# A change to a kernel

A Trainium2 kernel in raw Bass. Each change is traced through the code before it is run; then its result is given, and at the end why.

## The inputs

From the reference program:

~~~python
D_MODEL = 1024
BATCH = 1
SEQ = 512
DEPTH = 1
DEC_BATCH = 8
DEC_SEQ = 4
PAST_LEN = 2048
PAGE_SIZE = 128
HEAD_DIM = 64
NSA_HEADS = 8
NSA_KV_HEADS = 2
NSA_REP = NSA_HEADS // NSA_KV_HEADS
CMP_STRIDE = 16
CMP_BLOCK = 2 * CMP_STRIDE
CMP_HIDDEN = 2 * HEAD_DIM
SEL_BLOCK = 64
SEL_TOPN = 16
NSA_WINDOW = 512
NSA_QBLOCK = 64
DIL_HEADS = 4
DIL_CONFIGS = ((128, 1), (512, 4), (2048, 16))
N_DIL = 3
DIL_QBLOCK = 128
ROPE_THETA = 500000.0
ROPE_DIM = HEAD_DIM // 4
N_GROUPS = 4
EXPERTS_PER_GROUP = 8
N_EXPERTS = N_GROUPS * EXPERTS_PER_GROUP
EXPERT_TOPK = 2
EXPERT_FF = 256
MOE_BLOCK = 128
RMS_EPS = 1e-6
NSA_Q_DIM = NSA_HEADS * HEAD_DIM
NSA_KV_DIM = NSA_KV_HEADS * HEAD_DIM
DIL_DIM = DIL_HEADS * HEAD_DIM
SPLIT_POINTS = (NSA_Q_DIM,
                NSA_Q_DIM + 6 * NSA_KV_DIM,
                NSA_Q_DIM + 6 * NSA_KV_DIM + 3 * NSA_HEADS,
                NSA_Q_DIM + 6 * NSA_KV_DIM + 3 * NSA_HEADS + 3 * N_DIL * DIL_DIM)
~~~

The reference program's inputs, by name, type and shape:

~~~text
x_prompt: float32 [1, 512, 1024]
x_sample: float32 [8, 4, 1024]
cache_nsa_paged: float32 [1, 160, 128, 4, 2, 64]
cache_nsa_win: float32 [1, 8, 512, 2, 2, 64]
cache_dil_w128: float32 [1, 8, 128, 2, 4, 64]
cache_dil_w512: float32 [1, 8, 512, 2, 4, 64]
cache_dil_w2048: float32 [1, 8, 2048, 2, 4, 64]
page_table: int32 [8, 16]
norm_mix: float32 [1, 1024]
w_in: float32 [1, 1024, 5656]
cmp_pe_k: float32 [1, 32, 64]
cmp_w1_k: float32 [1, 2048, 128]
cmp_w2_k: float32 [1, 128, 64]
cmp_pe_v: float32 [1, 32, 64]
cmp_w1_v: float32 [1, 2048, 128]
cmp_w2_v: float32 [1, 128, 64]
w_branch_nsa: float32 [1, 512, 1024]
w_branch_dil: float32 [1, 256, 1024]
w_out: float32 [1, 1024, 1024]
norm_ffn: float32 [1, 1024]
router_grp_w: float32 [1, 1024, 4]
router_grp_b: float32 [1, 4]
router_exp_w: float32 [1, 1024, 32]
router_exp_b: float32 [1, 32]
expert_w_up: float32 [1, 32, 1024, 512]
expert_w_down: float32 [1, 32, 256, 1024]
norm_final: float32 [1024]
~~~

## The kernel

This version passes the check below. Parts that the changes do not touch are left out, as marked.

~~~python
import concourse.bass as bass
from concourse import mybir
from contextlib import ExitStack
import numpy as np
F32, I32, BF16 = mybir.dt.float32, mybir.dt.int32, mybir.dt.bfloat16
ALU, ACT, AX = mybir.AluOpType, mybir.ActivationFunctionType, mybir.AxisListType
P = 128
D = 1024
KD = D // P
TP, BS, SS = 512, 8, 4
TS = BS * SS
T = TP + TS
NT = TP // P
ROWS = [P] * NT + [TS]
HD, NH, KVH, REP = 64, 8, 2, 4
DH = 4
PAST, PAGE, NPAGE = 2048, 128, 16
STRIDE, CBLK = 16, 32
# ... lines 19 to 24 left out
C_MRG = C_DIL + 9 * DD
C_KC, C_VC, C_KS, C_VS, C_KW, C_VW = (C_KV + i * KVD for i in range(6))
WCH = C_MRG // 11
WINDOWS = (128, 512, 2048)
HALF = 8
# ... lines 30 to 32 left out
NG, EPG, NE, FF = 4, 8, 32, 256
# ... lines 34 to 63 left out
CREDIT = 1
MERGE_RING = 3
RAW = 3
class Link:
    def __init__(self, eng, sem, base=None):
        self.eng, self.sem, self.base, self.n = eng, sem, base, 0
# ... lines 70 to 78 left out
def upper_part(dve, out, src):
    return dve.tensor_copy(out, src)
def rest_part(dve, out, whole, upper):
    return dve.tensor_tensor(out, whole, upper, ALU.subtract)
def product_of_parts(pe, out, lhsT, rhs, first, last):
    a, b = lhsT, rhs
    pe.matmul(out, a[0], b[0], start=first, stop=False)
    pe.matmul(out, a[0], b[1], start=False, stop=False)
    return pe.matmul(out, a[1], b[0], start=False, stop=last)
def bc(ap, axis, shape):
    return ap.unsqueeze(axis).to_broadcast(shape)
class Program:
# ... lines 91 to 94 left out
    def sb(self, ctx, name, shape, dt=F32):
        return ctx.enter_context(self.nc.sbuf_tensor(name, shape, dt))
# ... lines 97 to 100 left out
    def ps(self, ctx, name, shape):
        return ctx.enter_context(self.nc.psum_tensor(name, shape, F32))
    def sem(self, name):
        self.used.append(self.nc.alloc_semaphore(name=name))
        return self.used[-1]
# ... lines 106 to 115 left out
    def credit(self):
# ... lines 117 to 122 left out
    def norm_and_project(self, rows, gain, s_x, s_gain, hT, hT_rest, hS, w, wu, wr, s_w, beside, tables_loaded):
        nc = self.nc
        w_in = self.i["w_in"][0]
# ... lines 126 to 132 stand in the diff
            s_act = self.lsem("proj_copied_by_act")
            s_dve = self.lsem("proj_copied_by_dve")
            ms = self.sb(s, "mix_ms", [P, 2 * (NT + 1)])
            squares = rows[:, 2, 2 * D:3 * D]
            s_sq = self.sem("mix_squares_summed")
# ... lines 138 to 153 stand in the diff
                def _(sp):
                    def load(u, k):
                        sp.wait_ge(s_mm[u], (NT + 1) * k + CREDIT)
                        sp.dma_start(w[:, u, :, :], w_in[:, bass.ds((2 * k + u) * WCH, WCH)]
                                     .rearrange("(k p) c -> p k c", p=P)).then_inc(s_w[u], 16)
                    beside["on_sync"](sp)
# ... lines 160 to 167 left out
                def _(pe):
                    def chunk(u, k):
                        pe.wait_ge(s_sp, 2 * k + u + 1 + CREDIT)
# ... lines 171 to 175 left out
                            return
                        tiles_of_chunk(u, k, range(NT + 1))
                    def transposes(t):
# ... lines 179 to 185 stand in the diff
                                ins.then_inc(s_tp, 1)
                    def prompt_products(u, t, n, cs):
                        tok = slice(t * P, (t + 1) * P)
                        for c in cs:
                            ins = product_of_parts(pe, acc[:, n % 8, 0:WCH],
                                                   (hT[:, c, tok], hT_rest[:, c, tok]),
                                                   (wu[:, u, c, :], wr[u](slice(c, c + 1))), c == 0, c == KD - 1)
                        return ins
                    def tiles_of_chunk(u, k, tiles):
                        for t in tiles:
# ... lines 196 to 198 left out
                            if t < NT:
                                prompt_products(u, t, n, range(KD)).then_inc(s_mm[u], 1)
                                continue
                            for c in range(KD):
                                for j in range(4):
                                    ins = pe.matmul(acc[TS * j:TS * (j + 1), n % 8, 0:QW], hS[:, c, :],
                                                    w[:, u, c, j * QW:(j + 1) * QW], start=c == 0, stop=c == KD - 1)
                            ins.then_inc(s_mm[u], 1)
# ... lines 207 to 219 stand in the diff
                        if t + 2 <= NT:
                            transposes(t + 2)
# ... lines 222 to 227 stand in the diff
                        if n % 2 == which:
                            eng.wait_ge(s_mm[u], (NT + 1) * k + t + 1 + CREDIT)
                            if t < NT:
                                copy(rows[:, t, bass.ds((2 * k + u) * WCH, WCH)], acc[:, n % 8, 0:WCH]).then_inc(done, 1)
                                continue
                            for j in range(4):
                                ins = copy(rows[:TS, t, bass.ds((2 * k + u) * WCH + j * QW, QW)],
                                           acc[TS * j:TS * (j + 1), n % 8, 0:QW])
                            ins.then_inc(done, 1)
                @block.scalar
                def _(act):
                    def rms(t):
                        n = ROWS[t]
                        act.wait_ge(s_x[t], 16)
                        if t > 0:
                            act.wait_ge(s_sq, t)
                        act.activation(squares[:n, :], rows[:n, t, 0:D], ACT.Square, accum_out=ms[:n, t:t + 1]).then_inc(s_sq, 1)
                        act.wait_ge(s_sq, t + 1)
                        act.activation(ms[:n, t:t + 1], ms[:n, t:t + 1], ACT.Sqrt, bias=self.eps[:n, :], scale=1.0 / D).then_inc(s_rms, 1)
                    def copy_turned(t):
# ... lines 248 to 254 stand in the diff
                    for t in range(NT + 1):
                        copy_turned(t)
                        if t + 2 <= NT:
                            rms(t + 2)
                    act.wait_ge(beside["s_cast"], 2)
                    with act.Fori(0, TURNS) as i:
                        for u in range(2):
                            copies(act, 0, act.copy, s_act, u, i)
                    copies(act, 0, act.copy, s_act, 0, TURNS)
                @block.gpsimd
                def _(pool):
                    beside["on_pool"](pool)
                    pool.wait_ge(s_mm[1], NT + 1 + CREDIT)
                    self.bias_steps[0](pool)
                @block.vector
                def _(dve):
                    link = Link(dve, s_norm)
                    def norm(t):
                        n = ROWS[t]
                        dve.wait_ge(s_rms, t + 1)
                        inv = ms[:n, NT + 1 + t:NT + 2 + t]
                        link(dve.reciprocal(inv, ms[:n, t:t + 1]))
# ... lines 277 to 284 stand in the diff
                        dve.wait_ge(s_up, 2 * k + u + 1 + CREDIT)
                        for cs in ((slice(0, KD),), (slice(0, NT + 1), slice(NT + 1, KD)))[u]:
                            ins = rest_part(dve, wr[u](cs), w[:, u, cs], wu[:, u, cs])
# ... lines 288 to 296 stand in the diff
                    split_hT(NT)
                    dve.wait_ge(beside["s_cast"], 2)
                    with dve.Fori(0, TURNS) as i:
                        split(1, i)
                        copies(dve, 1, dve.tensor_copy, s_dve, 0, i)
                        split(0, i + 1)
                        copies(dve, 1, dve.tensor_copy, s_dve, 1, i)
                    for m in range(MERGE_RING):
                        self.split_merge_w(dve, m)
                    copies(dve, 1, dve.tensor_copy, s_dve, 0, TURNS)
    def load_merge_w(self, sp, m):
# ... lines 308 to 313 stand in the diff
        upper_part(dve, self.merge_w_upper[:, q], self.merge_w[:, q]).then_inc(self.s_mu, 1)
        dve.wait_ge(self.s_mu, m + 1)
        rest_part(dve, self.merge_w_rest[:, q], self.merge_w[:, q], self.merge_w_upper[:, q]).then_inc(self.s_ms, 1)
    def finish_rows(self, rows, qrot, src, kcT, vc, hT, hT_rest, sg):
        nc = self.nc
        o = self.o
        n = NCH_P
        with ExitStack() as s:
# ... lines 322 to 330 stand in the diff
            s_qc = self.lsem("q_copied")
# ... lines 332 to 340 stand in the diff
            HT = T // 2
            _, bias_pe, bias_copied, bias_read = self.bias_steps
            self.credit()
            with nc.Block() as block:
                @block.sync
                def _(sp):
                    def next_merge_w(ms):
# ... lines 348 to 358 stand in the diff
                        sp.dma_start(dst, src).then_inc(self.s_rows_out, 16)
                    for t in range(NT + 1):
                        sp.wait_ge(s_rot[0], 2 * (t + 1) + CREDIT)
                        sp.wait_ge(s_rot[1], t + 1 + CREDIT)
                        if t < NT:
                            tok = slice(t * P, (t + 1) * P)
                            put(o["nsa_rows_prompt"][0, 0, tok].rearrange("t c g d -> t (c g d)"),
                                rows[:, t, C_KC:C_KW])
                            put(o["nsa_win_prompt"][0, 0, tok].rearrange("t c g d -> t (c g d)"),
# ... lines 368 to 374 left out
                        else:
# ... lines 376 to 378 left out
                                rows[:TS, t, C_KW:C_GATE])
                            for g in range(3):
# ... lines 381 to 411 stand in the diff
                            for g in range(KVH):
# ... lines 413 to 423 stand in the diff
                        pe.matmul(kp[:, 0:n - 1], self.w2k[:, g, :], hid[:, 0, g, 0:n - 1], start=g == 0, stop=g == 1)
                    for g in range(KVH):
# ... lines 426 to 432 stand in the diff
                    def merge_sigmoid(m):
                        if m >= 2:
                            act.wait_ge(s_mst[m % 2], 16 * (m // 2))
                        for half in range(2):
                            n = 2 * m + half
                            act.wait_ge(s_mm, n + 1)
                            act.activation(sg[:, m % 2, half * HT:(half + 1) * HT], mg[n % 3][:, 0:HT], ACT.Sigmoid).then_inc(s_sg, 1)
                        act.wait_ge(s_sg, 2 * m + 2)
                        act.dma_start(self.merge_d[m], sg[:, m % 2, :]).then_inc(s_mst[m % 2], 16)
                    for t in range(NT + 1):
                        act.copy(qrot[:ROWS[t], t, :], rows[:ROWS[t], t, 0:QD]).then_inc(s_qc, 1)
# ... lines 444 to 460 stand in the diff
                def rotate(eng, which, n, t, r):
                    m, a, hh = r.shape[0], r.shape[1], r.shape[2]
# ... lines 463 to 480 left out
                def _(dve):
                    def split_merge_w(m):
                        dve.wait_ge(s_mm, 2 * (m - MERGE_RING) + 2)
                        self.split_merge_w(dve, m)
                    def rotate_dil(t):
                        rotate(dve, 1, t, t, rows[:ROWS[t], t, C_DIL:C_MRG].rearrange(
                            "p (a h d) -> p a h d", a=3, d=HD)[:, :, 0:2 * DH])
# ... lines 488 to 503 stand in the diff
                        split_merge_w(2 * t + 5)
                    for m in range(14, 2 * KD):
                        split_merge_w(m)
                @block.gpsimd
                def _(pool):
                    for t in range(NT + 1):
                        m = ROWS[t]
# ... lines 511 to 524 left out
    def first_loads(self, rows, gain, w):
        nc = self.nc
        w_in = self.i["w_in"][0]
        s_w = [self.lsem(f"w_in_loaded{u}") for u in range(2)]
        s_x = [self.sem(f"x_loaded{t}") for t in range(NT + 1)]
# ... lines 530 to 553 stand in the diff
            for c in range(8):
                sp.dma_start(self.page_rows[c:P:8, 0, :], self.i["page_table"].rearrange("b p -> p b"),
                             allow_slow_non_contiguous=True).then_inc(self.s_pages, 16)
# ... lines 557 to 570 left out
        def bias_products(pool):
            pool.memset(self.ones[:, :], 1.0).then_inc(s_ones, 1)
# ... lines 573 to 593 left out
        def cast_masks(pool):
            pool.wait_ge(s_id, 16)
            pool.wait_ge(s_m, 16)
            pool.tensor_copy(self.ident_b[:, :], self.ident[:, :]).then_inc(s_cast, 1)
            pool.tensor_copy(self.masks_b[:, :], self.masks_f).then_inc(s_cast, 1)
# ... lines 599 to 605 stand in the diff
        return self.ks[:parts, a:a + n]
    def r(self, name):
        a, n = R_AT[name]
# ... lines 609 to 612 left out
    def prompt_nsa(self, rows, qrot, kcT, vc, spare, oT):
        nc = self.nc
        NC = NCH_P - 1
# ... lines 616 to 618 left out
        EX = 3
# ... lines 620 to 623 left out
        with ExitStack() as s:
# ... lines 625 to 665 left out
            with nc.Block() as block:
# ... lines 667 to 787 left out
                def _(pool):
                    pool.memset(vcz[:, :, :], 0.0).then_inc(s_z, 1)
                    pool.memset(cx[:, :, :], 0.0).then_inc(s_z, 1)
                    for k in range(N):
                        n = step(k)[3]
                        pool.wait_ge(s_co, k + 1)
                        part = ex[:, k % EX, :, 0:n]
                        pool.tensor_tensor(part, part, bc(st[:, k % 8, 3, :], 2, [P, 2, n]), ALU.mult).then_inc(s_sc, 1)
                @block.scalar
                def _(act):
# ... lines 798 to 807 left out
                    def copy_pT(k):
# ... lines 809 to 812 left out
                        act.copy(pT[:, k % 2, 1, 0:n], PT[:, 1, 0:n]).then_inc(s_pc[1], 1)
                    def copy_q(c):
                        act.wait_ge(s_qt, c + 1)
                        act.copy(qT[:, c, 1, :], q_place[c][:, 1, :]).then_inc(s_qc[1], 1)
# ... lines 817 to 827 left out
                    for k in range(-4, N):
                        if 0 <= k + 2 < N:
                            exps(k + 2)
                        if k == -1:
                            act.wait_ge(s_cd, 1)
                            part = cx[:, :, :, 0:NC]
                            act.activation(part, part, ACT.Exp, scale=SCALE).then_inc(s_ce, 1)
                        if k >= 0:
                            copy_pT(k)
                        if k == 1:
                            act.wait_ge(s_ct, 1)
                            act.copy(pcT[:, 1], PT[:, 1, :].rearrange("p (c r) -> p c r", c=PAIRS)).then_inc(s_cc[1], 1)
                @block.vector
                def _(dve):
# ... lines 842 to 876 left out
                    def compressed_probs():
                        dve.wait_ge(s_ce, 1)
                        part = cx[:, :, :, 0:NC]
# ... lines 880 to 887 left out
                        dve.tensor_tensor(part, part, bc(cst[:, 1], 3, [P, 2, PAIRS * NT, NC]), ALU.mult).then_inc(s_cp, 1)
# ... lines 889 to 919 left out
    def prompt_dilated(self, rows, spare, oT):
# ... lines 921 to 924 left out
        EX = 5
# ... lines 926 to 931 left out
        with ExitStack() as s:
# ... lines 933 to 958 left out
            with nc.Block() as block:
# ... lines 960 to 969 left out
                def _(pool):
                    for k in range(N):
                        c, i, g, kb, n = step(k)
                        pool.wait_ge(s_co, k // 3 + 1)
                        part = ex[:, k % EX, :, 0:n]
                        pool.tensor_tensor(part, part, bc(st[:, k // 3 % 4, 4, g, :], 2, [P, 2, n]), ALU.mult).then_inc(s_sc, 1)
# ... lines 976 to 1040 left out
                def _(act):
# ... lines 1042 to 1055 left out
                    def copy_pT(k):
# ... lines 1057 to 1060 left out
                        act.copy(pT[:, k % 2, 1, 0:n], PT[:, 1, 0:n]).then_inc(s_pc[1], 1)
# ... lines 1062 to 1137 left out
    def load_cache(self, sp, kind, i, part):
        kv, done = self.sd_kv[kind], self.s_sd[part][kind]
# ... lines 1140 to 1230 left out
    def sample_dilated(self, oT):
# ... lines 1232 to 1235 left out
        with ExitStack() as s:
# ... lines 1237 to 1252 left out
            tp = [self.ps(s, f"sd_tp{b}", [P, 512]) for b in range(4)]
# ... lines 1254 to 1258 left out
            s_ev = [self.sem("sd_kT_by_dve"), self.sem("sd_kT_by_act")]
# ... lines 1260 to 1488 left out
    def gather_half(self, pool, g):
        half = self.i["cache_nsa_paged"][0].rearrange("n (c p) x g d -> (n c) (p x g d)", p=STRIDE // 2)
# ... lines 1491 to 1493 left out
    def sample_nsa(self, oT):
# ... lines 1495 to 1550 left out
        with ExitStack() as s:
# ... lines 1552 to 1573 left out
            tp = [self.ps(s, f"sn_tp{j}", [P, 512]) for j in range(4)]
            hp = [self.ps(s, f"sn_hp{j}", [P, 512]) for j in range(2)]
            ss = self.ps(s, "sn_ss", [P, 512])
            mc = self.ps(s, "sn_misc", [P, 512])
            s_wu, s_w = self.sem("cmp_w1_upper_ready"), self.sem("cmp_w1_split")
# ... lines 1579 to 1582 left out
            s_mm = self.sem("sn_unit_multiplied")
# ... lines 1584 to 2059 left out
    def mix(self, oT, x2, gain, places, wu, wd, h2T, h2, sq, lg, ms):
        nc = self.nc
        HT = T // 2
        HK = KD // 2
        QT = D // 4
# ... lines 2065 to 2068 left out
        with ExitStack() as s:
# ... lines 2070 to 2072 left out
            ps = self.ps(s, "mx_ps", [P, 8, 512])
            logits = ps[:, 3, 0:(NT + 1) * L].rearrange("p (t l) -> p t l", l=L)
            s_w = [self.sem(f"mx_branch_w_loaded{h}") for h in range(2)]
# ... lines 2076 to 2080 left out
            s_x = self.sem("mx_x_loaded")
            s_mt = self.sem("mx_residual_summed")
            s_xr = self.sem("mx_x2_ready")
            s_gain = self.sem("ffn_gain_loaded")
# ... lines 2085 to 2089 left out
            s_ev = [self.sem("ffn_hT_by_dve"), self.sem("ffn_hT_by_act")]
# ... lines 2091 to 2097 left out
            def turned(i, half):
                return ps[:, 4 + 2 * (i % 2) + half, :].rearrange("p (a r) -> p a r", a=4)
            with nc.Block() as block:
                @block.sync
                def _(sp):
# ... lines 2103 to 2117 left out
                    wr, bias = self.wr, self.router_bias
# ... lines 2119 to 2134 left out
                def _(pe):
# ... lines 2136 to 2146 left out
                    def residual(n):
                        if n >= 3:
                            pe.wait_ge(s_xr, n - 2)
                        for k in range(KD):
# ... lines 2151 to 2156 left out
                            t, half = divmod(n - 1, 2)
# ... lines 2158 to 2197 left out
                    pool.tensor_copy(self.ones_earlier[:, :], self.rs[:, R_AT["ones"][0]:R_AT["ones"][0] + 2 * P]).then_inc(self.s_rb, 1)
# ... lines 2199 to 2226 left out
                def _(dve):
# ... lines 2228 to 2241 left out
                    def add(n):
                        dve.wait_ge(s_mt, n + 1)
                        if n == 0:
                            for j in range(4):
                                part = x2[:TS, NT, j * QT:(j + 1) * QT]
# ... lines 2247 to 2249 left out
                        t, half = divmod(n - 1, 2)
                        part = x2[:, t, half * 512:(half + 1) * 512]
# ... lines 2252 to 2286 left out
        self.s_up = [self.lsem(f"ex_up_done{j}") for j in range(RING)]
# ... lines 2288 to 2293 left out
    def experts(self, wu, wd, aT, small, lg, x2, yg, wt, blk, turns):
# ... lines 2295 to 2301 left out
        with ExitStack() as s:
            hT = self.sb(s, "ex_hT", [P, 2, KD, P])
# ... lines 2304 to 2314 left out
            gain = self.place_at("fi_gain", [P, D])
# ... lines 2316 to 2339 left out
            ones, earlier = self.ones_earlier[:, 0:P], self.ones_earlier[:, P:2 * P]
            tp = self.ps(s, "ex_tp", [P, 2, 512])
# ... lines 2342 to 2354 left out
            s_id = [self.sem(f"rt_{which}_ids_placed") for which in ("base", "later")]
# ... lines 2356 to 2359 left out
            s_up, s_sl, s_ac, s_ta, s_at, s_dn, s_yd, s_ya = (self.s_up, self.s_sl, self.s_ac, self.s_ta, self.s_at, self.s_dn,
# ... lines 2361 to 2370 left out
            s_x = self.sem("fi_x_ready")
# ... lines 2372 to 2378 left out
            with nc.Block() as block:
# ... lines 2380 to 2426 left out
                def _(pool):
                    def gather(pair, tokens):
# ... lines 2429 to 2431 left out
                        pool.indirect_dma_start(hg[:, q, :], None, self.h2_d, bass.IndirectOffsetOnAxis(ap=tokens, axis=0),
                                                bounds_check=T - 1, oob_is_err=False).then_inc(s_hg[q], 16)
                    def scatter(pair, rows):
# ... lines 2435 to 2439 left out
                        pool.indirect_dma_start(self.y_d, bass.IndirectOffsetOnAxis(ap=rows, axis=0), ys[:, q, :], None,
                                                bounds_check=2 * T - 1, oob_is_err=False).then_inc(s_y[q], 16)
# ... lines 2442 to 2482 left out
                def _(pe):
                    def turn_h(pair):
                        p, q, k, slot, use = pair
                        pe.wait_ge(s_hg[q], 16 * k + 16)
                        for half in range(2):
                            pe.wait_ge((s_hd, s_ha)[half], p + CREDIT)
# ... lines 2489 to 2491 left out
                            ins.then_inc((s_t0, s_th[q])[half], 1)
                    def up_proj(pair):
# ... lines 2494 to 2500 left out
                        ins.then_inc(s_up[slot], 1)
# ... lines 2502 to 2529 left out
                    def tokens_of_blocks(out, words, n_blocks, which):
                        pe.wait_ge(s_id[which], 1)
# ... lines 2532 to 2560 left out
                def _(act):
                    def silu(pair):
                        p, q, k, slot, use = pair
                        act.wait_ge(s_up[slot], use + CREDIT)
                        act.activation(sl[:, q, :], up_ps[:, q, 0:FF], ACT.Silu).then_inc(s_sl, 1)
                    def copy_h(pair):
                        p, q, k, slot, use = pair
                        act.wait_ge(s_th[q], k + 1 + CREDIT)
                        act.copy(hT[:, q, 4:8, :], half_h[1]).then_inc(s_ha, 1)
                    def copy_act(pair):
                        p, q, k, slot, use = pair
                        act.wait_ge(s_ta, p + 1 + CREDIT)
                        act.copy(aT[:, q, :, :], tq[:, 0:2 * P].rearrange("p (a r) -> p a r", a=2)).then_inc(s_at, 1)
                    def copy_y(pair):
# ... lines 2575 to 2577 left out
                        act.copy(ys[:, q, 0:512], dn_ps[:, 0, :]).then_inc(s_ya, 1)
# ... lines 2579 to 2605 left out
                    act.activation(ms[:, 1, 0:1], self.eps[:, :], ACT.Sqrt).then_inc(s_t, 1)
                    act.wait_ge(s_t, 1)
                    def rms(i):
                        t = order[i]
                        n = ROWS[t]
                        act.wait_ge(s_x, i + 1)
                        act.activation(yg[:n, t, 0, :], x2[:n, t, :], ACT.Square, accum_out=ms[:n, 0, t:t + 1]).then_inc(s_sq, 1)
                        act.wait_ge(s_sq, i + 1)
                        act.activation(ms[:n, 0, t:t + 1], ms[:n, 0, t:t + 1], ACT.Sqrt, bias=self.eps[:n, :],
                                       scale=1.0 / D).then_inc(s_r, 1)
# ... lines 2616 to 2618 left out
                def _(dve):
# ... lines 2620 to 2623 left out
                    def copy_h(pair):
                        p, q, k, slot, use = pair
                        dve.wait_ge(s_t0, p + 1 + CREDIT)
                        dve.tensor_copy(hT[:, q, 0:4, :], half_h[0]).then_inc(s_hd, 1)
                    def copy_y(pair):
# ... lines 2629 to 2631 left out
                        dve.tensor_copy(ys[:, q, 512:D], dn_ps[:, 1, :]).then_inc(s_yd, 1)
# ... lines 2633 to 2667 left out
                    tt(po[:, :, :], bc(df[:, :, :].rearrange("p j t -> p (j t)"), 2, [P, N2, BLK]), bc(r("place"), 1, [P, N2, BLK]),
                       ALU.is_equal).then_inc(s_id[0], 1)
# ... lines 2670 to 2692 left out
                    ids_in(wid_over, lambda j: bo[:, j * NTT:(j + 1) * NTT], MAXOVER).then_inc(s_id[1], 1)
# ... lines 2694 to 2738 left out
                    for i, t in enumerate(order):
                        n = ROWS[t]
                        for j in range(2):
# ... lines 2742 to 2745 left out
                            else:
                                ins.then_inc(s_x, 1)
# ... lines 2748 to 2750 left out
def shape_constants():
# ... lines 2752 to 2754 left out
    cs = np.zeros((P, NT + 1, 2, HALF), np.float32)
# ... lines 2756 to 2772 left out
def sample_constants():
# ... lines 2774 to 2784 left out
    tok = seq * SS + step
# ... lines 2786 to 2827 left out
def decoder_layer(nc, ins, consts, outs):
    with ExitStack() as ctx:
# ... lines 2830 to 2838 left out
        p.eps = p.sb(ctx, "eps", [P, 1])
        p.ones = p.sb(ctx, "ones", [P, 1])
        p.merge_w_rest = p.parts_place("merge_w_rest", [P, MERGE_RING, KD, P])
# ... lines 2842 to 2849 left out
        hT_rest = p.parts_place("hT_rest", [P, KD, T])
# ... lines 2851 to 2875 left out
        p.cs = p.sb(rows_life, "cos_sin", [P, NT + 1, 2, HALF])
        rows_as_parts = p.parts_place("rows_as_parts", [P, NT + 1, C_MRG])
        rows = p.sb(rows_life, "rows", [P, NT + 1, C_MRG])
        p.x_src = [ins["x_prompt"][0, t * P:(t + 1) * P, :] for t in range(NT)]
        p.x_src.append(ins["x_sample"].rearrange("b s d -> (b s) d"))
        QR = (NT + 1) * QD
        w_upper = p.parts_place("w_in_upper", [P, 2, KD, WCH])
        p.merge_w_upper = p.parts_place("merge_w_upper", [P, MERGE_RING, KD, P], skip=4 * KD * WCH)
        place = p.sb(rows_life, "qrot_and_spare", [P, QR + NT * (QD + DD) + KD * WCH - QR])
        qrot = place[:, 0:QR].rearrange("p (t c) -> p t c", c=QD)
        spare = place[:, QR:QR + NT * (QD + DD)]
# ... lines 2887 to 2892 stand in the diff
            hT = p.sb(source, "hT_upper", [P, KD, T], F32R)
            with ExitStack() as s:
                p.masks_f, gain = rows[:, 0, 2 * D:2 * D + MASKS_WIDTH], rows[:, 1, 2 * D:3 * D]
                w_rest = (lambda cs: rest_place[:, cs],
                          lambda cs: rows_as_parts[:, cs, C_MRG - WCH:C_MRG] if cs.stop <= NT + 1
                          else rest_place[:, cs.start + KD - NT - 1:cs.stop + KD - NT - 1])
                w = p.sb(s, "w_in_chunk", [P, 2, KD, WCH])
                s_w, s_x, s_gain, beside, tables_loaded = p.first_loads(rows, gain, w)
                p.norm_and_project(rows, gain, s_x, s_gain, hT, hT_rest, hS, w, w_upper, w_rest, s_w, beside, tables_loaded)
# ... lines 2902 to 2922 left out
        wu, wd = [p.sb(ctx, "ex_w_up0", [P, 2, KD, 2 * FF])], [p.sb(ctx, "ex_w_down0", [P, 2, 2, D])]
# ... lines 2924 to 2927 left out
        with ExitStack() as s:
            p.rs = p.sb(s, "route_constants", [P, R_WIDTH])
            lg = p.sb(s, "rt_logits", [P, NT + 1, NG + NE])
            with ExitStack() as mixed:
                p.wr = p.sb(mixed, "router_w", [P, KD, NG + NE])
                p.router_bias = p.sb(mixed, "router_bias", [P, NG + NE])
                gain = p.sb(mixed, "gain_ffn", [P, D])
# ... lines 2935 to 2960 left out
    arrays, ins, consts, outs = {}, {}, {}, {}
# ... lines 2962 to 2964 left out
        ins[name] = nc.dram_tensor(f"in_{name}", a.shape, mybir.dt.from_np(a.dtype), kind="ExternalInput").ap()
# ... lines 2966 to 2974 left out
~~~

## The check

Each version is built for the chip and then run in the instruction-level simulator with its race detector on. The run must end, and the outputs must be finite and agree with the reference within bounds. A version can fail by a data race, a semaphore race, a deadlock, NaN or inf, wrong values, a read of memory that it has not written, or a refusal by the build. The simulator fills memory that was never written with NaN and refuses most reads of bytes that still belong to an earlier tile.

## Change 1, to the kernel above

~~~diff
--- before.py
+++ after.py
@@ -126,7 +126,7 @@
         TURNS = C_MRG // WCH // 2
         QW = WCH // 4
         with ExitStack() as s:
-            acc = self.ps(s, "proj_acc", [P, 8, 512])
+            acc = self.acc
             s_up = self.lsem("w_in_upper_ready")
             s_sp = self.lsem("w_in_split")
             s_mm = [self.lsem(f"proj_accumulated{u}") for u in range(2)]
@@ -138,16 +138,16 @@
             s_h = self.sem("mix_h_ready")
             s_tp = self.sem("mix_transposed")
             s_ev = self.sem("mix_hT_copied")
-            s_hT = self.sem("mix_hT_split")
+            s_hT = self.sem("mix_hT_half_split")
+            s_up0, s_sp0 = self.sem("w_in_first_half_upper_ready"), self.sem("w_in_first_half_split")
             s_rms = self.sem("mix_rms_ready")
             s_norm = self.sem("mix_dve_chain")
             def turned(t, half):
                 return acc[:, ((5, 6), (7, 4))[t % 2][half], :].rearrange("p (a r) -> p a r", a=4)
-            def whole(t):
-                return rows[:, t, 0:KD * P].rearrange("p (k r) -> p k r", k=KD) if t < NT else hS[:, :, :]
             self.s_mw = [self.sem(f"merge_w_loaded{j}") for j in range(MERGE_RING)]
             self.s_mu = self.sem("merge_w_upper_ready")
             self.s_ms = self.sem("merge_w_split")
+            self.s_mm = self.sem("merge_half_summed")
             self.credit()
             with nc.Block() as block:
                 @block.sync
@@ -179,7 +179,7 @@
                         n = ROWS[t]
                         pe.wait_ge(s_h, t + 1)
                         if t >= 2:
-                            pe.wait_ge(s_ev, 2 * t - 2)
+                            pe.wait_ge(s_hT, 2 * t - 2)
                         for k in range(KD):
                             ins = pe.transpose(turned(t, k // 4)[:, k % 4, :n], rows[:n, t, D + k * P:D + (k + 1) * P], self.ident[:n, :n])
                             if k % 4 == 3:
@@ -207,13 +207,15 @@
                     pe.wait_ge(beside["s_ident"], 16)
                     transposes(0)
                     pe.wait_ge(s_hT, 1)
-                    pe.wait_ge(s_sp, 1 + CREDIT)
+                    pe.wait_ge(s_sp0, 1)
                     prompt_products(0, 0, 0, range(KD // 2))
                     transposes(1)
+                    pe.wait_ge(s_hT, 2)
+                    pe.wait_ge(s_sp, 1 + CREDIT)
                     prompt_products(0, 0, 0, range(KD // 2, KD)).then_inc(s_mm[0], 1)
                     transposes(2)
                     for t in range(1, NT + 1):
-                        pe.wait_ge(s_hT, t + 1)
+                        pe.wait_ge(s_hT, 2 * t + 2)
                         if t == NT:
                             pe.wait_ge(s_ev, 2 * (NT + 1))
                         tiles_of_chunk(0, 0, (t,))
@@ -222,6 +224,9 @@
                     with pe.Fori(0, TURNS) as i:
                         chunk(1, i)
                         chunk(0, i + 1)
+                    pe.wait_ge(self.s_ms, 1)
+                    for half in range(2):
+                        self.merge_half(pe, acc[:, 5 + half, 0:T // 2], 0, half, hT, hT_rest)
                 def copies(eng, which, copy, done, u, k):
                     for t in range(NT + 1):
                         n = 5 * u + t
@@ -248,7 +253,8 @@
                         for half in range(2):
                             act.wait_ge(s_tp, 2 * t + half + 1)
                             part = slice(4 * half, 4 * half + 4)
-                            act.copy(whole(t)[:, part, :], turned(t, half)[:, :, :ROWS[t]])
+                            if t == NT:
+                                act.copy(hS[:, part, :], turned(t, half)[:, :, :ROWS[t]])
                             act.copy(hT[:, part, t * P:t * P + ROWS[t]], turned(t, half)[:, :, :ROWS[t]]).then_inc(s_ev, 1)
                     rms(0)
                     rms(1)
@@ -277,8 +283,18 @@
                         dve.scalar_tensor_tensor(rows[:n, t, D:2 * D], rows[:n, t, 0:D], inv, gain[:n, :], ALU.mult, ALU.mult).then_inc(s_h, 1)
                     def split_hT(t):
                         tok = slice(t * P, t * P + ROWS[t])
-                        dve.wait_ge(s_ev, 2 * t + 2)
-                        rest_part(dve, hT_rest[:, :, tok], whole(t), hT[:, :, tok]).then_inc(s_hT, 1)
+                        for half in range(2):
+                            part = slice(4 * half, 4 * half + 4)
+                            dve.wait_ge(s_ev, 2 * t + half + 1)
+                            rest_part(dve, hT_rest[:, part, tok], turned(t, half)[:, :, :ROWS[t]], hT[:, part, tok]).then_inc(s_hT, 1)
+                    def split_first(half):
+                        cs = slice(half * KD // 2, (half + 1) * KD // 2)
+                        loaded, upper, done = ((beside["s_wh"], s_up0, s_sp0), (s_w[0], s_up, s_sp))[half]
+                        credit = half * CREDIT
+                        dve.wait_ge(loaded, 16 + credit)
+                        upper_part(dve, wu[:, 0, cs], w[:, 0, cs]).then_inc(upper, 1)
+                        dve.wait_ge(upper, 1 + credit)
+                        rest_part(dve, wr[0](cs), w[:, 0, cs], wu[:, 0, cs]).then_inc(done, 1)
                     def split(u, k):
                         dve.wait_ge(s_w[u], 16 * k + 16 + CREDIT)
                         upper_part(dve, wu[:, u], w[:, u]).then_inc(s_up, 1)
@@ -288,9 +304,10 @@
                         ins.then_inc(s_sp, 1)
                     dve.wait_ge(s_gain, 16)
                     norm(0)
-                    split(0, 0)
+                    split_first(0)
                     split_hT(0)
                     norm(1)
+                    split_first(1)
                     for t in range(2, NT + 1):
                         norm(t)
                         split_hT(t - 1)
@@ -308,6 +325,13 @@
         c = C_MRG + m * P
         sp.dma_start(self.merge_w[:, m % MERGE_RING], self.i["w_in"][0][:, c:c + P].rearrange("(k p) c -> p k c", p=P)
                      ).then_inc(self.s_mw[m % MERGE_RING], 16)
+    def merge_half(self, pe, out, m, half, hT, hT_rest):
+        q = m % MERGE_RING
+        tok = slice(half * T // 2, (half + 1) * T // 2)
+        for c in range(KD):
+            ins = product_of_parts(pe, out, (self.merge_w_upper[:, q, c, :], self.merge_w_rest[:, q, c, :]),
+                                   (hT[:, c, tok], hT_rest[:, c, tok]), c == 0, c == KD - 1)
+        ins.then_inc(self.s_mm, 1)
     def split_merge_w(self, dve, m):
         q = m % MERGE_RING
         dve.wait_ge(self.s_mw[q], 16 * (m // MERGE_RING) + 16)
@@ -322,9 +346,9 @@
             ra = self.sb(s, "rot_products", [P, 2, 4, 3 * 8 * HALF])
             xT = self.sb(s, "pc_xT", [P, 2, 8, KVH, n])
             hid = self.sb(s, "pc_hidden", [P, 2, KVH, n])
-            tp = [self.ps(s, f"pc_tp{j}", [P, 512]) for j in range(2)]
-            hp = [self.ps(s, f"pc_hp{j}", [P, 512])[:, 0:KVH * n].rearrange("p (g c) -> p g c", g=KVH) for j in range(2)]
-            kp = self.ps(s, "pc_kp", [P, 512])
+            tp = [self.acc[:, j, :] for j in range(2)]
+            hp = [self.acc[:, 2 + j, 0:KVH * n].rearrange("p (g c) -> p g c", g=KVH) for j in range(2)]
+            kp = self.acc[:, 4, :]
             s_tp, s_h, s_g = self.sem("pc_transposed"), self.sem("pc_hidden_summed"), self.sem("pc_gelu_done")
             s_xT = [self.sem("pc_k_xT_copied"), self.sem("pc_v_xT_copied")]
             s_kv, s_out = self.sem("pc_compressed"), self.sem("pc_compressed_copied")
@@ -332,9 +356,9 @@
             s_gt = self.lsem("gates_ready")
             s_rot = [self.lsem(f"rows_rotated_by_{e}") for e in ("pool", "dve")]
             s_rc = [self.lsem(f"rot_chain_of_{e}") for e in ("pool", "dve")]
-            mg = [self.ps(s, f"merge_ps{j}", [P, 512]) for j in range(3)]
+            mg = [self.acc[:, 5 + j, :] for j in range(3)]
             s_ms = self.s_ms
-            s_mm = self.sem("merge_half_summed")
+            s_mm = self.s_mm
             s_sg = self.sem("merge_gate_half_ready")
             s_mst = [self.sem(f"merge_gates_stored{j}") for j in range(2)]
             s_src = self.sem("compressor_source_copied")
@@ -348,11 +372,12 @@
                         for m in ms:
                             sp.wait_ge(s_mm, 2 * (m - MERGE_RING) + 2)
                             self.load_merge_w(sp, m)
+                    next_merge_w((3,))
                     for t in range(NT):
                         for kg in range(4):
                             c = C_KC + kg * HD
                             sp.dma_start(src[8 * t:8 * t + 8, kg], rows[:, t, c:c + HD]).then_inc(s_src, 16)
-                    next_merge_w((3, 4))
+                    next_merge_w((4, 5))
                     sp.wait_ge(s_gt, NT + 1 + CREDIT)
                     def put(dst, src):
                         self.n_rows_out += 1
@@ -381,31 +406,25 @@
                                 w = WINDOWS[g]
                                 put(o[f"dil{w}_sample"][0][:, w - SS:w].rearrange("b s c g d -> b s (c g d)"),
                                     rows[:TS, t, col_q(g) + DD:col_q(g) + 3 * DD])
-                        next_merge_w(((5, 6), (7, 8), (9, 10), (11, 12), (13, 14, 15))[t])
+                        next_merge_w(((6, 7), (8, 9), (10, 11), (12, 13), (14, 15))[t])
                 @block.tensor
                 def _(pe):
                     def merge_gate(m):
                         pe.wait_ge(s_ms, m + 1)
-                        q = m % MERGE_RING
                         for half in range(2):
                             n = 2 * m + half
                             if n >= 3:
                                 pe.wait_ge(s_sg, n - 2)
-                            tok = slice(half * HT, (half + 1) * HT)
-                            for c in range(KD):
-                                ins = product_of_parts(pe, mg[n % 3][:, 0:HT],
-                                                       (self.merge_w_upper[:, q, c, :], self.merge_w_rest[:, q, c, :]),
-                                                       (hT[:, c, tok], hT_rest[:, c, tok]), c == 0, c == KD - 1)
-                            ins.then_inc(s_mm, 1)
+                            self.merge_half(pe, mg[n % 3][:, 0:HT], m, half, hT, hT_rest)
                     def hidden(kv):
                         pe.wait_ge(s_xT[kv], 1)
                         for j in range(16):
                             ins = pe.matmul(hp[kv][:, :, 0:n - 1], self.w1[:, kv, j, :],
                                             xT[:, kv, j % 8, :, j // 8:j // 8 + n - 1], start=j == 0, stop=j == 15)
                         ins.then_inc(s_h, 1)
-                    merge_gate(0)
                     bias_pe(pe, kp)
-                    merge_gate(1)
+                    for m in (1, 2, 3):
+                        merge_gate(m)
                     pe.wait_ge(s_src, 16 * 4 * NT)
                     for kv in range(2):
                         for j in range(8):
@@ -413,11 +432,11 @@
                                 ins = pe.transpose(tp[kv][:, (2 * j + g) * n:(2 * j + g + 1) * n],
                                                    src[:, 2 * kv + g, 2 * j:2 * j + 2, :].rearrange("c a d -> c (a d)"), self.ident[:n, :n])
                         ins.then_inc(s_tp, 1)
-                    merge_gate(2)
+                    merge_gate(4)
                     hidden(0)
-                    merge_gate(3)
+                    merge_gate(5)
                     hidden(1)
-                    merge_gate(4)
+                    merge_gate(6)
                     pe.wait_ge(s_g, 2)
                     bias_read(pe)
                     for g in range(KVH):
@@ -426,7 +445,7 @@
                         ins = pe.matmul(kp[0:n - 1, P + g * HD:P + (g + 1) * HD], hid[:, 1, g, 0:n - 1], self.w2v[:, :],
                                         start=True, stop=True)
                     ins.then_inc(s_kv, 1)
-                    for m in range(5, 2 * KD):
+                    for m in range(7, 2 * KD):
                         merge_gate(m)
                 @block.scalar
                 def _(act):
@@ -444,17 +463,17 @@
                     for t in range(NT + 1):
                         g = rows[:ROWS[t], t, C_GATE:C_DIL]
                         act.activation(g, g, ACT.Sigmoid).then_inc(s_gt, 1)
-                    merge_sigmoid(0)
-                    merge_sigmoid(1)
+                    for m in range(4):
+                        merge_sigmoid(m)
                     act.wait_ge(s_tp, 2)
                     act.copy(xT[:, 1], tp[1][:, :].rearrange("p (j g c) -> p j g c", j=8, g=KVH)).then_inc(s_xT[1], 1)
-                    merge_sigmoid(2)
+                    merge_sigmoid(4)
                     bias_read(act)
                     for kv in range(2):
                         act.wait_ge(s_h, kv + 1)
                         act.activation(hid[:, kv, :, 0:n - 1], hp[kv][:, :, 0:n - 1], ACT.Gelu_apprx_tanh,
                                        bias=self.pe_bias[:, kv:kv + 1]).then_inc(s_g, 1)
-                    for m in range(3, 2 * KD):
+                    for m in range(5, 2 * KD):
                         merge_sigmoid(m)
                     for j in range(2):
                         act.wait_ge(s_mst[j], 16 * KD)
@@ -488,16 +507,16 @@
                     bias_copied(dve, kp)
                     rotate_dil(0)
                     split_merge_w(3)
+                    rotate_dil(1)
+                    split_merge_w(4)
                     dve.wait_ge(s_tp, 1)
                     dve.tensor_copy(xT[:, 0], tp[0][:, :].rearrange("p (j g c) -> p j g c", j=8, g=KVH)).then_inc(s_xT[0], 1)
-                    split_merge_w(4)
                     split_merge_w(5)
-                    rotate_dil(1)
                     split_merge_w(6)
+                    split_merge_w(7)
                     dve.wait_ge(s_kv, 1)
                     dve.tensor_copy(kcT, kp[:, 0:n - 1]).then_inc(s_out, 1)
                     dve.tensor_copy(vc, kp[0:n - 1, P:2 * P]).then_inc(s_out, 1)
-                    split_merge_w(7)
                     for t in range(2, NT + 1):
                         rotate_dil(t)
                         split_merge_w(2 * t + 4)
@@ -530,24 +549,34 @@
         s_id, s_gain, s_eps = self.sem("identity_loaded"), self.sem("gain_loaded"), self.sem("eps_and_zeros_ready")
         s_cmp, s_m, s_c = self.sem("cmp_w_loaded"), self.sem("masks_loaded"), self.sem("tables_loaded")
         s_cast = self.sem("masks_cast")
+        s_wh = self.sem("w_in_first_half_loaded")
         self.s_pages = self.sem("page_table_loaded")
+        def load_x(sp, t):
+            sp.dma_start(rows[:ROWS[t], t, 0:D], self.x_src[t]).then_inc(s_x[t], 16)
+        def load_first_half(sp, half, sem):
+            cs = slice(half * KD // 2, (half + 1) * KD // 2)
+            sp.dma_start(w[:, 0, cs, :], w_in[half * D // 2:(half + 1) * D // 2, 0:WCH].rearrange("(k p) c -> p k c", p=P)).then_inc(sem, 16)
         self.credit()
         with nc.Block() as block:
             @block.sync
             def _(sp):
-                for t in range(NT + 1):
-                    sp.dma_start(rows[:ROWS[t], t, 0:D], self.x_src[t]).then_inc(s_x[t], 16)
-                    if t == 1:
-                        sp.dma_start(w[:, 0, :, :], w_in[:, 0:WCH].rearrange("(k p) c -> p k c", p=P)).then_inc(s_w[0], 16)
+                load_x(sp, 0)
+                sp.dma_start(gain, self.i["norm_mix"][0].partition_broadcast(P)).then_inc(s_gain, 16)
+                load_first_half(sp, 0, s_wh)
+                load_x(sp, 1)
+                load_first_half(sp, 1, s_w[0])
             @block.scalar
             def _(act):
-                act.dma_start(gain, self.i["norm_mix"][0].partition_broadcast(P)).then_inc(s_gain, 16)
                 act.dma_start(self.ident[:, :], self.c["ident"]).then_inc(s_id, 16)
+                act.wait_ge(s_eps, 1)
+                act.activation(self.ones[:, :], self.eps[:, :], ACT.Sqrt)
             @block.vector
             def _(dve):
                 dve.memset(self.eps[:, :], EPS).then_inc(s_eps, 1)
                 dve.memset(self.w2k[:, :, :], 0.0).then_inc(s_eps, 1)
         def load_tables(sp):
+            for t in range(2, NT + 1):
+                load_x(sp, t)
             sp.dma_start(w[:, 1, :, :], w_in[:, WCH:2 * WCH].rearrange("(k p) c -> p k c", p=P)).then_inc(s_w[1], 16)
             sp.dma_start(self.masks_f, self.c["masks"]).then_inc(s_m, 16)
             sp.dma_start(self.cs[:, :, :, :], self.c["cos_sin"]).then_inc(s_c, 16)
@@ -599,7 +628,7 @@
         def bias_ready(act):
             act.wait_ge(s_bd, 1)
         self.bias_steps = bias_products, bias_pe, bias_copied, bias_ready
-        beside = dict(on_sync=load_tables, on_pool=cast_masks, s_ident=s_id, s_cast=s_cast)
+        beside = dict(on_sync=load_tables, on_pool=cast_masks, s_ident=s_id, s_cast=s_cast, s_wh=s_wh)
         return s_w, s_x, s_gain, beside, tables_loaded
     def k(self, name, parts=P):
         a, n = K_AT[name]
@@ -2887,6 +2916,7 @@
         kcT = p.sb(rows_life, "prompt_kcT", [P, NCH_P - 1])
         vc = p.sb(rows_life, "prompt_vc", [NCH_P - 1, KVD])
         with ExitStack() as source:
+            p.acc = p.ps(source, "proj_acc", [P, 8, 512])
             rest_place = p.parts_place("w_in_rest", [P, 2 * KD - NT - 1, WCH])
             hS = p.place_at("hT_sample", [P, KD, TS], skip=4 * (2 * KD - NT - 1) * WCH)
             pc_src = p.sb(source, "prompt_cmp_source", [NCH_P, 4, STRIDE, HD])
~~~

### Trace

1. Hunks in order.
- `acc = self.acc`: all eight PSUM banks now live across `norm_and_project` and `finish_rows`.
- `s_hT` renamed; new `s_up0`, `s_sp0`; `whole` removed; `self.s_mm` allocated early.
- `transposes` waits on `s_hT` instead of `s_ev`.
- PE start: waits `s_sp0`, then `s_hT >= 2` and `s_sp`; the loop waits `2 * t + 2`.
- PE tail: merge gate 0 into banks 5, 6.
- `copy_turned`: the fp32 copy only for `t == NT` into `hS`.
- `split_hT` reads PSUM `turned(t, half)` per half; new `split_first`.
- DVE order: `split_first(0)`, `split_first(1)` replace `split(0, 0)`.
- `merge_half` factored out.
- `tp` banks 0-1, `hp` 2-3, `kp` 4, `mg` 5-7 of `acc`.
- `finish_rows`: SP, PE, ACT, DVE merge steps reordered.
- `first_loads`: x0, gain, w halves, x1 on SP; ACT Sqrt into `ones`; x2 to x4 move to `load_tables`; `s_wh`.
- `p.acc` allocated in `source`.

2. `s_hT` counts. It now rises by 2 per tile, to 10. `transposes(2)` overwrites banks 5, 6 and waits `s_hT >= 2`: DVE has read both halves of tile 0, each after `s_ev` said ACT finished. `transposes(3)` (banks 7, 4) waits 4; `transposes(4)` waits 6. Tile products wait 4 at t = 1, 10 at t = 4. The first products use c 0..3 only, covered by `s_hT >= 1` and `s_sp0 >= 1`. The counts match.

3. Do ACT and DVE read one bank together? `split_hT(t)` half 0 waits `s_ev >= 2t + 1`, raised by ACT's last copy of that bank. ACT is then on half 1, another bank. For t = 4 the `hS` copy precedes the `hT` copy, and the increment sits on the latter; the Trainium skill, "PSUM — Partial Sum Buffer", calls the ScalarE queue strict FIFO, and both are reads of the bank. The `tensor_tensor` takes one PSUM input, which is legal. `hT_rest` is written by DVE as before.

4. Bank 4 for tile 4 of chunk (0, 0), n = 4. Bank 4 held `turned(3, 1)`. PE waits `s_hT >= 10`, beyond the 8 that frees it. Chunk (1, 0) uses n = 5..9, banks 5, 6, 7, 0, 1; banks 5, 6 held tile 4, freed by the same 10. Closed by `pe.wait_ge(s_hT, 2 * t + 2)`.

5. Deadlock in the prologue? DVE: norm(0), `split_first(0)` (`s_wh >= 16`), split_hT(0) needs `s_ev` 1, 2 from `transposes(0)`. norm(1), `split_first(1)`. norm(2) needs rms(2), issued after `copy_turned(0)`, needing x2 from `load_tables`, which `beside["on_sync"](sp)` issues first. split_hT(1) needs `transposes(1)`, which needs `s_h >= 2`. norm(3) needs rms(3) after `copy_turned(1)`; norm(4) needs rms(4) after `copy_turned(2)`, and `transposes(2)` needs `s_h >= 3`, `s_hT >= 2`, both earlier. `transposes(3)` follows `s_hT >= 4` from split_hT(1). No cycle forms.

6. `split_first` credits. Half 0 uses plain semaphores with credit 0: 16, 1, 1. Half 1 uses `s_w[0] >= 17`, `s_up >= 2`, and raises `s_up`, `s_sp` once each, as `split(0, 0)` did; `split(1, 0)` then waits `s_up >= 3`. `wr[0](cs)` is `rest_place[:, 0:4]` and `[4:8]`. The reload `load(0, 1)` waits `s_mm[0] >= 6`, which follows both splits through PE.

7. Merge gate 0 at the PE tail writes banks 5, 6. Their last users are chunk (1, 4), n = 5, 6, copied by DVE (n = 5) and ACT (n = 6). DVE's copy precedes `split_merge_w(0)` in its queue, and PE waits `s_ms >= 1`. ACT's copy of bank 6 must be covered by a wait on `s_act` in `chunk`; those lines are left out. Chunk (0, 5) reuses banks 0, 1 after n = 8 (ACT) and n = 9 (DVE), so a working guard there waits for ACT's copy of n = 8, which comes after n = 6 in ACT's queue. The final copies read banks 0..4 only.

8. Aliasing of `merge_w_upper`. It is placed with `skip=4 * KD * WCH`, over `wu[:, 1]`; the split in the passing order already writes it there, after DVE waited for chunk (1, 4). The merge loads on SP in this block are left out. PE reads slot 0 after `s_ms >= 1`. `s_mm` reaches 2 in this block and is a plain `sem`, like `s_ms`, which already crosses blocks.

9. Banks in `finish_rows`. `bias_pe(pe, kp)` writes bank 4, `merge_gate(1)` n = 2 writes bank 7, transposes write banks 0, 1. The last copies of the earlier block read banks 0..4. Order here rests on the block boundary; the passing code put freshly allocated PSUM tensors over the same eight banks, so the boundary must have separated them physically. Whether names matter to the detector, the Trainium skill does not say. n = 3 writes bank 5 after `s_sg >= 1`, the sigmoid of n = 0.

10. Merge ring, run by hand. Split m waits `s_mm >= 2(m - 3) + 2` and its load. SP: load 3 needs 2 (met), src copies, load 4 needs gate 1, load 5 gate 2. PE: gates 1, 2 need `s_ms` 2, 3, met earlier; gate 3 needs split 3, after `bias_copied`, `rotate_dil(0)`. DVE: rotate_dil(1), split 4 (load 4, `s_mm >= 4`), then `s_tp >= 1`, given after gate 3. ACT sigmoids 0..3 need `s_mm` up to 8 and, for 2 and 3, the stores of gates 0 and 1 (`s_mst`). Gate 4 needs split 4 and `s_sg >= 7`. DVE split 5, then split 6 needs load 6, issued after the t = 0 puts (`s_rot[1] >= 2`, pool rotation) and `s_mm >= 8`. Load 7 needs gate 4. Split 7 needs `s_mm >= 10`. Gate 6 needs split 6 and `s_sg >= 11` for n = 13, that is sigmoid(5) half 0. ACT reaches it after both gelus, which need `s_h >= 2`; `hidden(1)` precedes gate 6. Gate 5 n = 11 needs `s_sg >= 9`, from sigmoid(4), before the gelus. `bias_read(act)` needs `bias_copied`, early. Then `s_kv` follows gate 6. Loads 8, 9 need `s_rot[1] >= 3` and gates 5, 6. Loads 10, 11 need rotate_dil(2); the last, 14, 15, follow t = 4. Every wait has an earlier producer.

11. The Sqrt into `ones`. It waits `s_eps >= 1`; DVE's two memsets raise it in queue order, eps first. It carries no increment. The later writer is `pool.memset(self.ones...)` in the next block, after `s_mm[1] >= 6`, which follows PE, `s_h`, and ACT's later `s_rms` increments. Sqrt of eps is finite and overwritten. No `bias=` is passed; the same form appears in `experts`, and the operands are fp32 SBUF.

12. Removed write to `rows[:, t, 0:1024]`: only `split_hT` read it through `whole`. x in those columns is overwritten by projection copies after norm(t), ordered through PE's `s_mm`. PSUM use stays eight banks.

13. Weighing. No certain fault appears in the printed lines. The riskiest new access is the merge gate 0 write to bank 6 against ACT's earlier copy, closed only through the `s_act` guard in `chunk`; bank 5 is closed by `pe.wait_ge(self.s_ms, 1)`. Next is the unsignalled Sqrt. The version is expected to pass.

Verdict before the run: it passes the check (chance of passing: 72 in 100).

### Result

The version passed the check. It also gave the right result on a Trainium2 chip.

## Why change 1 passed

A near version read memory that it had not written, or went out of bounds:

~~~text
RuntimeError: Attempt to read data for psum tensor merge_ps0 (id: 7) accessed memory that's potentially conflicting with
  - proj_acc (line 102, 
~~~

From that version to this one:

~~~diff
--- before.py
+++ after.py
@@ -127,5 +127,5 @@
         QW = WCH // 4
         with ExitStack() as s:
-            acc = self.ps(s, "proj_acc", [P, 8, 512])
+            acc = self.acc
             s_up = self.lsem("w_in_upper_ready")
             s_sp = self.lsem("w_in_split")
@@ -347,7 +347,7 @@
             xT = self.sb(s, "pc_xT", [P, 2, 8, KVH, n])
             hid = self.sb(s, "pc_hidden", [P, 2, KVH, n])
-            tp = [self.ps(s, f"pc_tp{j}", [P, 512]) for j in range(2)]
-            hp = [self.ps(s, f"pc_hp{j}", [P, 512])[:, 0:KVH * n].rearrange("p (g c) -> p g c", g=KVH) for j in range(2)]
-            kp = self.ps(s, "pc_kp", [P, 512])
+            tp = [self.acc[:, j, :] for j in range(2)]
+            hp = [self.acc[:, 2 + j, 0:KVH * n].rearrange("p (g c) -> p g c", g=KVH) for j in range(2)]
+            kp = self.acc[:, 4, :]
             s_tp, s_h, s_g = self.sem("pc_transposed"), self.sem("pc_hidden_summed"), self.sem("pc_gelu_done")
             s_xT = [self.sem("pc_k_xT_copied"), self.sem("pc_v_xT_copied")]
@@ -357,5 +357,5 @@
             s_rot = [self.lsem(f"rows_rotated_by_{e}") for e in ("pool", "dve")]
             s_rc = [self.lsem(f"rot_chain_of_{e}") for e in ("pool", "dve")]
-            mg = [self.ps(s, f"merge_ps{j}", [P, 512]) for j in range(3)]
+            mg = [self.acc[:, 5 + j, :] for j in range(3)]
             s_ms = self.s_ms
             s_mm = self.s_mm
@@ -2917,4 +2917,5 @@
         vc = p.sb(rows_life, "prompt_vc", [NCH_P - 1, KVD])
         with ExitStack() as source:
+            p.acc = p.ps(source, "proj_acc", [P, 8, 512])
             rest_place = p.parts_place("w_in_rest", [P, 2 * KD - NT - 1, WCH])
             hS = p.place_at("hT_sample", [P, KD, TS], skip=4 * (2 * KD - NT - 1) * WCH)
~~~

Gate 0 of the merge is now summed at the tail of `norm_and_project`, by `self.merge_half(pe, acc[:, 5 + half, 0:T // 2], 0, half, hT, hT_rest)`, and read one method later by `merge_sigmoid(0)` through `mg[0]` and `mg[1]`. A PSUM result therefore crosses from one method to the next. The checker's rule, as the message shows for this read and as it holds for most reads, is that a read must come through the tensor that owns the bytes.

The near version kept `acc = self.ps(s, "proj_acc", ...)` and `mg = [self.ps(s, f"merge_ps{j}", ...)]`. `merge_gate(0)` no longer ran in `finish_rows`, so nothing had written `merge_ps0` before its first read, and its bytes were last written as `proj_acc`. The message names both tensors; in the printed lines the first reader of `merge_ps0` is the sigmoid of n = 0, since its next writer, n = 3, waits for `s_sg >= 1`. In the original kernel the same two allocations were safe because `merge_gate(0)` wrote `mg[0]` under its own name before `s_mm` released the sigmoid.

This version allocates `p.acc = p.ps(source, "proj_acc", [P, 8, 512])` once and sets `mg = [self.acc[:, 5 + j, :] for j in range(3)]`. Banks 5 and 6 are then written and read under one live tensor, ordered by `act.wait_ge(s_mm, n + 1)`. Whether `merge_ps0` would have landed on bank 5 on a chip is not run.

The trace in hindsight. Steps 2, 5 and 10 closed the counts and cycles. No step checked that `mg[0]`, `mg[1]` read gate 0 under the tensor that wrote it; step 9 left names open, and the near version's message shows the checker follows them.

In step 10, `s_sg >= 7` is the larger of gate 4's two waits, 6 at n = 8 and 7 at n = 9. In step 11, the Sqrt in `experts` has the same operand form but carries `.then_inc(s_t, 1)`, so it says nothing about the missing increment.

Steps 7, 8 and 9 rested on left-out lines and the block boundary. The simulator pass settles, for the checker, bank 6 and the unsignalled Sqrt; the chip run gave right values.

To carry over. When a matmul moves into an earlier block and its PSUM result is read in a later one, check that writer and reader use the same allocation and bank, and that the allocation stays live across both blocks.
